# A change to a kernel

A Trainium2 kernel in raw Bass. Each change is traced through the code before it is run; then its result is given, and at the end why.

## The inputs

From the reference program:

~~~python
D_MODEL = 1024
BATCH = 1
SEQ = 512
DEPTH = 2
HEAD_DIM = 64
MEM_LEN = 256
NORM_EPS = 1e-6
Q_BLOCK = 128
NEG_INF = -1e30
FORCE_SCORE = 1e9
NSA_HEADS = 8
NSA_KV_HEADS = 2
NSA_GROUP = NSA_HEADS // NSA_KV_HEADS
NSA_CMP_LEN = 32
NSA_CMP_STRIDE = 16
NSA_SEL_LEN = 64
NSA_TOP_N = 8
NSA_WINDOW = 512
NSA_Q_BLOCK = 64
SWA_HEADS = 8
SWA_KV_HEADS = 2
SWA_GROUP = SWA_HEADS // SWA_KV_HEADS
SWA_WINDOW = 128
MLA_HEADS = 8
MLA_Q_RANK = 256
MLA_KV_RANK = 128
MLA_NOPE_DIM = 64
MLA_ROPE_DIM = 32
MLA_V_DIM = 64
ROPE_THETA = 10000.0
FOX_HEADS = 8
XA_HEADS = 4
N_BRANCH = 4
BRANCH_WIDTH = 512
D_FF = ((8 * D_MODEL + 3 * 256 - 1) // (3 * 256)) * 256
NSA_Q_COLS = NSA_HEADS * HEAD_DIM
NSA_KV_COLS = NSA_KV_HEADS * HEAD_DIM
SWA_Q_COLS = SWA_HEADS * HEAD_DIM
SWA_KV_COLS = SWA_KV_HEADS * HEAD_DIM
FOX_COLS = FOX_HEADS * HEAD_DIM
IN_COLS = sum(IN_SPLITS)
kernel_name = "hybrid_nsa_swa_mla_fox_gated_trunk"
~~~

The reference program's inputs, by name, type and shape:

~~~text
x: float32 [1, 512, 1024]
mem: float32 [1, 256, 1024]
positions: int32 [1, 512]
mix_norm_pre: float32 [2, 1024]
w_in: float32 [2, 1024, 4032]
nsa_cmp_w: float32 [2, 2, 32, 64, 64]
nsa_cmp_pe: float32 [2, 2, 32, 64]
swa_sinks: float32 [2, 8]
mla_q_norm: float32 [2, 256]
mla_w_q_up: float32 [2, 256, 768]
mla_kv_norm: float32 [2, 128]
mla_w_kv_up: float32 [2, 128, 1024]
fox_f_bias: float32 [2, 8]
w_branch: float32 [2, 4, 512, 1024]
w_gate: float32 [2, 4, 1024, 1024]
w_out: float32 [2, 1024, 1024]
mix_norm_post: float32 [2, 1024]
xa_norm_pre: float32 [2, 1024]
xa_mem_norm: float32 [2, 1024]
xa_w_q: float32 [2, 1024, 256]
xa_w_kv: float32 [2, 1024, 512]
xa_w_o: float32 [2, 256, 1024]
xa_norm_post: float32 [2, 1024]
ffn_norm_pre: float32 [2, 1024]
ffn_w_in: float32 [2, 1024, 5632]
ffn_w_out: float32 [2, 2816, 1024]
ffn_norm_post: float32 [2, 1024]
~~~

## The kernel

This version passes the check below. Parts that the changes do not touch are left out, as marked.

~~~python
import math
from contextlib import ExitStack
import concourse.bass as bass
import numpy as np
from concourse import mybir
from concourse.alu_op_type import AluOpType as ALU
F32 = mybir.dt.float32
F32R = mybir.dt.float32r
I32 = mybir.dt.int32
ACT = mybir.ActivationFunctionType
P = 128
S = 512
NT = S // P
D = 1024
KT = D // P
# ... lines 16 to 19 left out
HD = 64
H = 8
# ... lines 22 to 27 left out
ROT = 32
QR, KVR = 256, 128
BW = 512
# ... lines 31 to 34 left out
NO_SINK = 3e38
CREDIT = 2
RING = 4
_cols = np.cumsum([0, 512, 128, 128, 128, 128, 128, 128, 24, 512, 128, 128, 256, 128, 32, 512, 512, 512, 8]).tolist()
(C_NQ, C_NKC, C_NVC, C_NKS, C_NVS, C_NKW, C_NVW, C_NG, C_SQ, C_SK, C_SV,
# ... lines 40 to 45 stand in the diff
        out[name] = at
        at += n
    return out, at
UNITS = [("misc", 1), ("nsa", 10), ("gate0", 8), ("swa", 6), ("br0", 4), ("gate1", 8), ("mla", 3), ("br1", 4),
         ("qup", 2), ("kvup", 2), ("gate2", 8), ("br2", 4), ("fox", 12), ("gate3", 8), ("br3", 4), ("wout", 8),
         ("xq", 2), ("xkv", 4), ("xo", 2), ("ffin", 2 * FK), ("ffout", 3 * KT)]
UB, NU = offsets(UNITS)
CHUNKS = [("misc", 1), ("nsa", 10), ("cmp", 2), ("gate0", 8), ("swa", 6), ("br0", 8), ("gate1", 8), ("mla", 3),
          ("br1", 8), ("qup", 8), ("kvup", 8), ("gate2", 8), ("br2", 8), ("fox", 12), ("gate3", 8), ("br3", 8),
          ("wout", 8), ("xq", 2), ("xkv", 4), ("xo", 8), ("ffin", 2 * FK), ("ffout", KT)]
CB, NCH = offsets(CHUNKS)
PASSES = [("cmp", 8), ("sel", 8), ("win", 8), ("swa", 8), ("mla", 8), ("fox", 8), ("xa", XH)]
# ... lines 58 to 85 left out
RB, NRS = offsets(RESIDS)
# ... lines 87 to 91 left out
PJ_KV, PJ_N = 8, 16
# ... lines 93 to 101 left out
class Pass:
    def __init__(self, name, grouped=False, slopes=False, sink=False, gate=None, filler=(), heads=H):
        self.name, self.grouped, self.slopes, self.sink = name, grouped, slopes, sink
        self.gate, self.filler, self.heads = gate, filler, heads
# ... lines 106 to 116 left out
    def q_chunk(self, n):
        return SWA_AT[n] if self.name == "swa" else n
    def keys(self, i):
# ... lines 120 to 123 left out
        lo = max(i - 1, 0) if self.name == "swa" else 0
        return lo * P, (i + 1 - lo) * P
    def tiles(self, i):
        k0, w = self.keys(i)
        return (1, w) if w < P else (w // P, P)
    def slope(self, h):
# ... lines 130 to 136 stand in the diff
    def staged_at(self, n):
        span = self.steps // dict(ITEMS)[self.name]
        return 0 if n == 1 else span * (n - 1) + 1
def whole(name):
    return [(name, k) for k in range(dict(UNITS)[name])]
CMP = Pass("cmp", grouped=True, slopes=True, gate=0, filler=whole("gate0")[:5])
SEL = Pass("sel", grouped=True, slopes=True, gate=1, filler=whole("gate0")[5:] + whole("swa")[:2])
WIN = Pass("win", grouped=True, slopes=True, gate=2, filler=whole("swa")[2:])
SWA = Pass("swa", grouped=True, slopes=True, sink=True, filler=whole("gate1") + whole("mla"))
MLA = Pass("mla", filler=whole("gate2"))
FOX = Pass("fox", filler=whole("gate3"))
XA = Pass("xa", heads=XH)
def build(nc, x, mem, positions, mix_norm_pre, w_in, nsa_cmp_w, nsa_cmp_pe, swa_sinks, mla_q_norm, mla_w_q_up,
# ... lines 150 to 152 left out
    with ctx:
        def sb(name, shape, dt=F32, stack=ctx):
            return stack.enter_context(nc.sbuf_tensor(name, shape, dt))
        def sem(name):
            return ctx.enter_context(nc.semaphore(name))
# ... lines 158 to 164 left out
        ring = sb("ring", [P, RING, S])
        work, squares = ring[:, 0:2, :], ring[:, 2:4, :]
        ident = sb("ident", [P, P])
        ones = sb("ones", [P, P])
        dist = sb("dist", [P, (NT * (NT + 1) // 2) * P])
# ... lines 170 to 178 stand in the diff
        head_sink = sb("head_sink", [P, L * H, 2])
        head_now = sb("head_now", [P, H, 2])
        evac_scale = sb("evac_scale", [P, 2, 12])
        pick = sb("pick", [P, H], F32R)
        with ExitStack() as norms:
# ... lines 184 to 186 left out
        gate_tanh = sb("gate_tanh", [P, NT, 3 * H])
        coef = sb("coef", [P, 3, NT, H])
# ... lines 189 to 200 left out
        acc = [ctx.enter_context(nc.psum_tensor(f"acc{k}", [P, S], F32)) for k in range(2)]
# ... lines 202 to 204 left out
        with ExitStack() as st:
# ... lines 206 to 212 left out
            ang = sb("ang", [R_END, 3, S], stack=st)
            mem_ms = sb("mem_ms", [P, 3, MT], stack=st)
        with ExitStack() as st:
# ... lines 216 to 219 left out
            q_hi = sb("q_hi", [P, 2, S], F32R, st)
            q_lo = sb("q_lo", [P, 2, S], F32R, st)
            k_hi = sb("k_hi", [P, 2, S], F32R, st)
            k_lo = sb("k_lo", [P, 2, S], F32R, st)
# ... lines 224 to 227 left out
            with ExitStack() as mix:
                proj = sb("proj", [P, PJ_N, S], F32, mix)
# ... lines 230 to 239 left out
        block_in = [proj[:, c:c + 2, :].rearrange("p a b -> p (a b)").rearrange("p (l c) -> p l c", l=CMP_LEN)
                    for c in (14, 12)]
        m_f32 = wide_flat[:, 0:KT * M].rearrange("p (k m) -> p k m", k=KT)
        y_nsa = proj[:, 11:15, :]
        vc_feat = proj[:, 10, 0:NCP]
        logit, cum, exp_neg, softplus = (proj[0:H, 12 + n, :] for n in range(4))
        diag = squares[:, 0, :]
# ... lines 247 to 252 stand in the diff
        part_ready = sem("part_ready")
        acc_free = [sem(f"acc_free{k}") for k in range(2)]
        q_high = sem("q_high")
        qk_ready = sem("qk_ready")
        kg_high = sem("kg_high")
# ... lines 258 to 290 left out
        rope = sem("rope")
        rot_high = sem("rot_high")
# ... lines 293 to 309 left out
        s_far = sem("s_far")
        s_dist = sem("s_dist")
        s_masked = sem("s_masked")
        s_mem = sem("s_mem")
        s_mem_rstd = sem("s_mem_rstd")
# ... lines 315 to 320 stand in the diff
            w = ps.keys(i)[1]
            if ps is CMP:
                return dist_cmp[:, i, :]
            if ps is SWA:
# ... lines 325 to 327 left out
            if ps is XA:
# ... lines 329 to 332 left out
        def unit_at(l, u, j):
            return l * NU + 2 * j + u
# ... lines 335 to 340 left out
        def wait_chunk_read(eng, l, name, c):
            c += CB[name]
            wait_apart(eng, acc_free[c % 2], free_at(l, c, 1, 0) + 1)
        def wait_chunk(eng, l, name, k, j, n):
            q = SHAPE[name.rstrip("0123")][0]
            if n == q - 1:
                eng.wait_ge(w_used, unit_at(l, UB[name] + k, j) + 3)
            else:
                eng.wait_ge(part_ready, l * NPT + (2 * (q - 1)) * j + (PTB[name] + k * (q - 1) + n + 1))
        def units(eng, name, body, first=0, count=None):
            n = (dict(UNITS)[name] if count is None else count)
            if n // 2 > 1:
                with eng.Fori(0, n // 2) as j:
                    body(first, j)
                    body(first + 1, j)
            elif n // 2 == 1:
                body(first, 0)
# ... lines 358 to 365 stand in the diff
        block = ctx.enter_context(nc.Block())
        @block.sync
        def _(sp):
            sp.dma_start(x_tok, x[0].rearrange("(t p) d -> p t d", p=P)).then_inc(s_in, 16)
            sp.dma_start(mem_in[:, :, :], mem[0].rearrange("(t p) d -> p t d", p=P)).then_inc(s_in, 16)
            w_in_v = w_in.rearrange("l (k p) n -> l p k n", p=P)
            gate_v = w_gate.rearrange("l b (k p) n -> l b p k n", p=P)
            branch_v = w_branch.rearrange("l b (k p) n -> l b p k n", p=P)
            q_up_v = mla_w_q_up.rearrange("l (k p) n -> l p k n", p=P)
# ... lines 375 to 381 left out
            def slot(u, kts, cols):
                return w_f32[:, u % 2, 0:kts * cols].rearrange("p (k n) -> p k n", k=kts)
            def load(l, name, k, j, src, kts, cols):
                u = UB[name] + k
                sp.wait_ge(w_ready, unit_at(l, u, j) + 1)
                sp.dma_start(slot(u, kts, cols), src).then_inc(w_raw[u % 2], 16)
            sp.wait_ge(s_slot, 1)
            with sp.Fori(0, L) as l:
                u = UB["misc"]
                sp.wait_ge(w_ready, unit_at(l, u, 0) + 1)
                s3 = slot(u, KT, P)
                sp.dma_start(s3[:, :, R_R:R_END], w_in_v[l, :, :, C_MKR:C_FQ]).then_inc(w_raw[u % 2], 16)
# ... lines 394 to 399 stand in the diff
                    units(sp, name, body)
                def gate(b):
                    w_cols(gate_v[l, b], f"gate{b}", 0)
                def branch(b):
                    def body(k, j):
                        load(l, f"br{b}", k, j, branch_v[l, b, :, :, bass.ds(k * 256 + j * 512, 256)], BW // P, 256)
                    units(sp, f"br{b}", body)
                w_cols(w_in_v[l], "nsa", C_NQ)
                gate(0)
                w_cols(w_in_v[l], "swa", C_SQ)
                branch(0)
# ... lines 411 to 418 stand in the diff
                w_cols(w_in_v[l], "fox", C_FQ)
                gate(3)
                branch(3)
                w_cols(out_v[l], "wout", 0)
                w_cols(xq_v[l], "xq", 0)
                w_cols(xkv_v[l], "xkv", 0)
                units(sp, "xo", lambda k, j: load(l, "xo", k, j, xo_v[l, :, :, k * 512:(k + 1) * 512], 2, 512))
                units(sp, "ffin", lambda k, j: load(l, "ffin", k, j, ff_in_v[l, :, :, bass.ds(k * FF + j * P, P)],
                                                    KT, P))
                with sp.Fori(0, KT // 2) as c:
                    for half in range(2):
                        k0 = 0
                        for n, kts in enumerate(FF_UNITS):
                            load(l, "ffout", 3 * half + n, 3 * c,
                                 ff_out_v[l, :, k0:k0 + kts, bass.ds(c * (2 * P) + half * P, P)], kts, P)
                            k0 += kts
            for t in range(NT):
                sp.wait_ge(s_act, KT + 2 * (t + 1))
                sp.dma_start(out[0].rearrange("(t p) d -> p t d", p=P)[:, t, :], x_tok[:, t, :]).then_inc(s_out, 16)
            sp.wait_ge(s_out, 16 * NT)
        @block.gpsimd
        def _(pool):
            pool.sem_inc(summed, CREDIT)
            pool.memset(w_f32[:, 0, :], 0.0).then_inc(s_slot, 1)
            with nc.allow_non_contiguous_dma(reason="small inputs"):
# ... lines 444 to 456 left out
                pool.dma_start(head_sink[:, :, 1],
                               swa_sinks.rearrange("(o l) h -> o (l h)", o=1).to_broadcast([P, L * H])).then_inc(s_rows, 16)
# ... lines 459 to 475 left out
            pool.memset(evac_scale[:, 1, 0:4], -(HD ** -0.5)).then_inc(s_scale, 1)
            pool.wait_ge(s_scale, 1)
            for c in range(4):
                pool.memset(evac_scale[0:HD, 0, c:c + 1], -(HD ** -0.5) / CMP.slope(2 * c))
                pool.memset(evac_scale[HD:P, 0, c:c + 1], -(HD ** -0.5) / CMP.slope(2 * c + 1)).then_inc(s_scale, 1)
# ... lines 481 to 505 left out
            def power(l, name):
                for c in range(dict(NORMS)[name]):
                    sq = l * NSQ + (SQB[name] + c)
                    pool.wait_ge(squared, sq + 1)
                    if c == 0:
                        nc.gpsimd.tensor_tensor(square_sum[:, :], squares[:, 0, :], zero[:, 0:1].to_broadcast([P, S]),
                                                ALU.add).then_inc(summed, 1)
                    else:
                        pool.wait_ge(summed, sq + 2)
                        nc.gpsimd.tensor_tensor(square_sum[:, :], square_sum[:, :], squares[:, c % 2, :],
                                                ALU.add).then_inc(summed, 1)
# ... lines 517 to 543 left out
        def _(act):
            def split_high_part(l, u, j):
                act.wait_ge(w_raw[u % 2], raw_at(l, u, j))
                act.wait_ge(w_used, unit_at(l, u, j) + 1)
                nc.scalar.activation(w_hi[:, u % 2, :], w_f32[:, u % 2, :], ACT.Copy).then_inc(w_high, 1)
            def next_unit(l, name, k, j):
                split_high_part(l, UB[name] + k + 1, j)
            def evac(l, name, k, j, n, out_ap, in_ap=None, func=ACT.Copy, scale=1.0):
# ... lines 552 to 555 left out
                nc.scalar.activation(out_ap, src, func, scale=scale).then_inc(acc_free[c % 2], 1)
            def project(l, name, to, scale=1.0, table=None):
                q = SHAPE[name][0]
                def body(k, j):
                    next_unit(l, name, k, j)
                    for n in range(q):
                        by = scale if table is None else evac_scale[:, table, bass.ds(2 * j + k, 1)]
                        evac(l, name, k, j, n, to(k * q + n, 2 * q * j), scale=by)
                units(act, name, body)
            def square_chunk(l, name, c, src, scale=1.0):
# ... lines 566 to 569 left out
                nc.scalar.activation(squares[:, c % 2, :], src, ACT.Square, scale=scale).then_inc(squared, 1)
            def split_chunk(l, name, c, dst, src):
                act.wait_ge(split_in, l * NSI + (SIB[name] + c + 1))
                nc.scalar.activation(dst, src, ACT.Copy).then_inc(split_high, 1)
            def norm_split(l, name, before):
                act.wait_ge(w_used, unit_at(l, UB[before], 0) + 2)
                for c in range(KT):
                    split_chunk(l, name, c, h_hi[:, c, :], work[:, c % 2, :])
            def turn_high_part(l, name, n, k, dst, src):
                t = l * NTN + n + (TB[name] + k)
                act.wait_ge(turned, t + 3)
                nc.scalar.activation(dst, src, ACT.Copy).then_inc(turn_high, 1)
# ... lines 582 to 586 left out
            def attend(l, ps, values, key_chunk=None):
# ... lines 588 to 590 left out
                buf = proj_x if ps is XA else proj
                keys = {"cmp": NCP, "xa": M}.get(ps.name, S)
                def copy_filler(n):
# ... lines 594 to 596 left out
                    elif name == "swa":
                        evac(l, name, k, 0, 0, proj[:, SWA_AT[k], :], scale=evac_scale[:, 0, k:k + 1])
                    else:
                        evac(l, name, k, 0, 0, wide[:, k, :], func=ACT.Tanh, scale=0.5)
                def split_group_keys():
                    if ps is CMP:
                        wait_chunk_read(act, l, "cmp", 0)
                    act.wait_ge(scored, st + 4 * NT)
                    for kv in range(KVH):
                        for half in range(2):
                            src = kg32[:, kv, :] if ps is CMP else proj[kv * HD:(kv + 1) * HD, key_chunk, :]
                            ins = nc.scalar.activation(k_hi[half * HD:(half + 1) * HD, kv, 0:keys], src, ACT.Copy)
                    ins.then_inc(kg_high, 1)
                def stage(n):
# ... lines 611 to 617 stand in the diff
                        nc.scalar.activation(q_hi[:, n % 2, :], buf[:, ps.q_chunk(n), :], ACT.Copy).then_inc(q_high, 1)
                def probabilities(s):
                    h, i = divmod(s, NT)
                    w = ps.keys(i)[1]
                    act.wait_ge(biased, st + (s + 3))
# ... lines 623 to 625 left out
                    nc.scalar.activation(ring[:, s % RING, 0:w], ring[:, s % RING, 0:w], ACT.Exp,
                                         bias=neg_max[:, s % 4:s % 4 + 1], scale=-1.0,
                                         accum_out=row_sum[:, s % 4:s % 4 + 1]).then_inc(exped, 1)
                def high(s):
                    n, rows = ps.tiles(s % NT)
# ... lines 631 to 633 left out
                def out_high_part(h):
                    if ps is WIN:
                        if h % 2:
                            act.wait_ge(head_done, l * NHD + (HB[ps.name] + h + 3))
                            nc.scalar.activation(y_hi[:, h // 2, :], y_nsa[:, h // 2, :], ACT.Copy).then_inc(out_high, 1)
                    elif ps.gate is None:
                        act.wait_ge(applied, st + (4 * h + 6))
                        nc.scalar.activation(y_hi[h % 2 * HD:(h % 2 + 1) * HD, h // 2, :], o_acc[h % 2][0:HD, :],
                                             ACT.Copy).then_inc(out_high, 1)
# ... lines 643 to 648 left out
                for s in range(ps.steps + 6):
# ... lines 650 to 656 left out
                    for n, (name, k) in enumerate(ps.filler):
                        if ps.copied_at(n) == s:
                            copy_filler(n)
                        if ps.split_at(n) == s:
                            next_unit(l, name, k, 0)
                    late = 8 if ps is WIN else 6
# ... lines 663 to 669 stand in the diff
                square_chunk(l, nm, c, acc[ch % 2][:, :], scale)
                nc.scalar.activation(wide[:, c, :], acc[ch % 2][:, :], ACT.Copy, scale=scale).then_inc(acc_free[ch % 2], 1)
            for c in range(KT):
                act.wait_ge(s_pe, c + 2)
# ... lines 674 to 683 stand in the diff
                    act.wait_ge(s_act, KT)
                    square_chunk(l, "mix_pre", c, trunk[:, c, :])
                norm_split(l, "mix_pre", "misc")
                next_unit(l, "misc", 0, 0)
                evac(l, "misc", 0, 0, 0, narrow[:, :])
                project(l, "nsa", lambda c, r_: proj[:, bass.ds(r_ + c, 1), :], table=0)
                act.wait_ge(ng_turned, l + 1)
                act.wait_ge(s_act, KT)
                nc.scalar.activation(gate_tanh[:, :, :], SUMS[:, 0:NT * 3 * H].rearrange("p (t g) -> p t g", t=NT),
                                     ACT.Tanh, scale=0.5).then_inc(ng_tanh, 1)
# ... lines 694 to 697 left out
                attend(l, SWA, ("v_swa", 1, P, NT), PJ_K["swa"])
                branch(l, 1)
                wait_chunk_read(act, l, "mla", 1)
                wait_chunk_read(act, l, "mla", 2)
                for c in range(2):
                    square_chunk(l, "mlaq", c, proj[:, LATENT_AT[c], :])
                for c in range(2):
# ... lines 705 to 715 stand in the diff
                act.wait_ge(forget, l * 9 + 2)
                nc.scalar.activation(exp_neg, logit, ACT.Exp, scale=-1.0).then_inc(forget_act, 1)
                act.wait_ge(forget_act, l * 2 + 1)
                nc.scalar.activation(softplus, exp_neg, ACT.Ln, bias=1.0).then_inc(forget_act, 1)
                attend(l, FOX, ("v_fox", 4, P, NT))
                branch(l, 3)
                act.wait_ge(w_used, unit_at(l, UB["wout"], 0) + 2)
                for c in range(KT):
                    act.wait_ge(merged, l * NMG + (NMG - KT + c + 1))
                    nc.scalar.activation(h_hi[:, c, :], trunk[:, c, :], ACT.Copy).then_inc(split_high, 1)
                for c in range(KT):
                    next_unit(l, "wout", c, 0)
# ... lines 728 to 748 left out
                def ff(j, last=False):
# ... lines 750 to 753 left out
                    nc.scalar.activation(work[:, 0, :], acc[c % 2][:, :], ACT.Tanh, scale=0.5).then_inc(ff_tanh, 1)
                    next_unit(l, "ffin", 1, j)
                    act.wait_ge(acc_free[(c + 1) % 2], free_at(l, c + 1, 1, j) + 1)
                    nc.scalar.activation(a_hi[:, bass.ds(j, 1), :], work[:, 0, :], ACT.Copy).then_inc(split_high, 1)
                with act.Fori(0, FK) as j:
                    ff(j)
                for c in range(KT):
# ... lines 761 to 764 left out
                    act.wait_ge(w_used, unit_at(l, UB["ffout"] + 3 * c + 2, 0) + 3)
                    square_chunk(l, "ffn_post", c, acc[ch % 2][:, :])
                    nc.scalar.activation(wide[:, c, :], acc[ch % 2][:, :], ACT.Copy).then_inc(acc_free[ch % 2], 1)
            for n in range(2 * NT):
                act.wait_ge(s_pe, KT + 1 + n + 1)
                nc.scalar.activation(x_tok[:, n // 2, (n % 2) * S:(n % 2 + 1) * S], turn[n % 2][:, :],
                                     ACT.Copy).then_inc(s_act, 1)
        @block.tensor
        def _(pe):
# ... lines 774 to 778 left out
            def product(dst, lhs, rhs, n, count, last_sem=None, added=0):
# ... lines 780 to 782 left out
                if last_sem is not None and n == count - 1:
# ... lines 784 to 788 left out
            def unit_terms(l, name, k, j, n0, n1, rhs, free=S):
# ... lines 790 to 792 left out
                for n in range(n0, n1):
                    m, r = divmod(n, per)
                    c = CB[name] + k * q + m
                    if n == 0:
                        pe.wait_ge(w_ready, unit_at(l, u, j) + 3)
                    if r == 0:
                        pe.wait_ge(acc_free[c % 2], free_at(l, c, q, j))
                    cols = P if name == "misc" else q * width
# ... lines 801 to 831 left out
            def attend(l, ps, values):
# ... lines 833 to 838 left out
                def score(s):
                    h, i = divmod(s, NT)
                    k0, w = ps.keys(i)
                    item, slot, rows = ps.item(h)
# ... lines 843 to 888 left out
            def branch(l, b):
                if b == 0:
                    wait_apart(pe, nsa_out, l * 4 + 4)
                else:
                    wait_apart(pe, head_done, l * NHD + (HB[("swa", "mla", "fox")[b - 1]] + H + 2))
                units(pe, f"br{b}", lambda k, j: whole_unit(l, f"br{b}", k, j, y_rhs))
            def when_split(l, name, rhs):
                waited = set()
                def of_chunk(kt):
                    if kt not in waited:
                        pe.wait_ge(split_ready, l * NSP + (SPB[name] + kt + 1))
                    waited.add(kt)
                    return rhs(kt)
                return of_chunk
            def project(l, name, rhs=h_rhs, free=S, after=None):
                count = dict(UNITS)[name]
                if after is None:
                    units(pe, name, lambda k, j: whole_unit(l, name, k, j, rhs, free))
                    return
                whole_unit(l, name, 0, 0, when_split(l, after, rhs), free)
                if count > 1:
                    whole_unit(l, name, 1, 0, rhs, free)
                if count > 2:
                    with pe.Fori(0, count // 2 - 1) as j:
                        whole_unit(l, name, 2, j, rhs, free)
                        whole_unit(l, name, 3, j, rhs, free)
# ... lines 915 to 943 left out
            with pe.Fori(0, L) as l:
# ... lines 945 to 947 left out
                wait_chunk_read(pe, l, "misc", 0)
# ... lines 949 to 953 left out
                for cv in range(2):
# ... lines 955 to 959 left out
                    pe.wait_ge(acc_free[c % 2], free_at(l, c, 1, 0))
# ... lines 961 to 995 left out
                wait_chunk_read(pe, l, "kvup", 7)
# ... lines 997 to 999 left out
                wait_chunk_read(pe, l, "fox", 11)
# ... lines 1001 to 1020 left out
                for c in range(KT):
                    ch = CB["ffout"] + c
                    n = kt0 = 0
                    pe.wait_ge(acc_free[ch % 2], free_at(l, ch, 1, 0))
                    for k, kts in enumerate(FF_UNITS):
                        u = UB["ffout"] + 3 * c + k
                        pe.wait_ge(w_ready, unit_at(l, u, 0) + 3)
                        for kt in range(kts):
                            if c == 0:
                                pe.wait_ge(split_ready, l * NSP + (SPB["ffa"] + kt0 + kt + 1))
# ... lines 1031 to 1038 left out
            for n in range(2 * NT):
                t, half = divmod(n, 2)
# ... lines 1041 to 1047 left out
        def _(dve):
            dve.sem_inc(w_ready, CREDIT)
            dve.sem_inc(trunk_new, 1)
            dve.sem_inc(rope, 1)
            dve.sem_inc(acc_free[0], 1)
            dve.sem_inc(acc_free[1], 1)
# ... lines 1054 to 1056 left out
            def split_rest(l, u, j):
                dve.wait_ge(w_high, unit_at(l, u, j) + 1)
                nc.vector.tensor_tensor(w_lo[:, u % 2, :], w_f32[:, u % 2, :], w_hi[:, u % 2, :].bitcast(F32),
                                        ALU.subtract).then_inc(w_ready, 1)
            def next_unit(l, name, k, j):
                split_rest(l, UB[name] + k + 1, j)
            def gain(l, name, c):
                return gains[:, bass.ds(l * NG + (GB[name] + c), 1)]
            def rstd_rows(l, name, width):
                n = dict(NORMS)[name]
                dve.wait_ge(token_sums, l * NNORM + NB_OF[name] + 1)
                nc.vector.tensor_scalar(mean_sq[:, :], SUMS[:, 0:NT], 1.0 / width, EPS, ALU.mult,
                                        ALU.add).then_inc(ms_ready, 1)
                dve.wait_ge(rstd_ready, l * NNORM + NB_OF[name] + 1)
                nc.vector.tensor_tensor(diag.rearrange("p (t c) -> p t c", t=NT),
                                        ident[:, :].unsqueeze(1).to_broadcast([P, NT, P]),
                                        rstd[:, :].unsqueeze(2).to_broadcast([P, NT, P]), ALU.mult).then_inc(diag_ready, 1)
# ... lines 1074 to 1077 left out
            def norm(l, name, width, src, hi, lo):
                n = dict(NORMS)[name]
                rstd_rows(l, name, width)
                for c in range(n + 1):
                    if c < n:
                        if c > 1:
                            dve.wait_ge(split_ready, l * NSP + (SPB[name] + c - 1))
                        nc.vector.scalar_tensor_tensor(work[:, c % 2, :], src(c), gain(l, name, c), RBC[:, :], ALU.mult,
                                                       ALU.mult).then_inc(split_in, 1)
# ... lines 1087 to 1090 left out
            def add_to_trunk(l, name, phase):
                rstd_rows(l, name, D)
                wait_chunk_read(dve, l, phase, KT - 1)
                for c in range(KT + 1):
                    at = l * NRS + (RB[name] + c)
                    if c < KT:
                        if c > 1:
                            dve.wait_ge(trunk_new, at)
                        nc.vector.scalar_tensor_tensor(work[:, c % 2, :], wide[:, c, :], gain(l, name, c), RBC[:, :],
                                                       ALU.mult, ALU.mult).then_inc(scaled_out, 1)
                    if c > 0:
                        dve.wait_ge(scaled_out, at)
                        nc.vector.tensor_tensor(trunk[:, c - 1, :], trunk[:, c - 1, :], work[:, (c - 1) % 2, :],
                                                ALU.add).then_inc(trunk_new, 1)
# ... lines 1105 to 1108 left out
            def value_turns(l, name, count, rows, tiles):
                for n in range(count):
                    bank = turn[(TB[name] + n) % 2][0:rows, 0:tiles * P].rearrange("p (t f) -> p t f", t=tiles)
                    at = (slice(0, rows), slice(0, tiles), slice(n * P, (n + 1) * P))
                    turn_rest(l, name, 0, n, v_lo[at], bank, v_hi[at])
            def attend(l, ps, values, key_chunk=None):
                st = l * (4 * NHD) + 4 * HB[ps.name]
                items = dict(ITEMS)[ps.name]
                buf = proj_x if ps is XA else proj
                keys = {"cmp": NCP, "xa": M}.get(ps.name, S)
                def split_group_keys():
                    dve.wait_ge(kg_high, l * NKG + (KGB[ps.name] + 1))
                    own = [slice(0, HD) if ps is CMP else slice(kv * HD, (kv + 1) * HD) for kv in range(KVH)]
                    for kv in range(KVH):
                        src = kg32[:, kv, :] if ps is CMP else proj[own[kv], key_chunk, :]
                        ins = nc.vector.tensor_tensor(k_lo[own[kv], kv, 0:keys], src,
                                                      k_hi[own[kv], kv, 0:keys].bitcast(F32), ALU.subtract)
                    ins.then_inc(kg_low, 1)
                    dve.wait_ge(kg_low, l * NKG + (KGB[ps.name] + 1))
                    for kv in range(KVH):
                        other = slice(HD, P) if own[kv].start == 0 else slice(0, HD)
                        nc.vector.tensor_copy(k_lo[other, kv, 0:keys], k_lo[own[kv], kv, 0:keys].bitcast(F32))
                def stage(n):
                    dve.wait_ge(q_high, l * NIT + (IB[ps.name] + n + 1))
                    if ps is MLA:
                        nc.vector.tensor_tensor(k_lo[0:HD, n % 2, :], proj[0:HD, PJ_KV + n, :],
                                                k_hi[0:HD, n % 2, :].bitcast(F32), ALU.subtract)
# ... lines 1136 to 1143 stand in the diff
                    w = ps.keys(i)[1]
                    dve.wait_ge(turned, l * NTN + (TB[ps.name] + max(s - RING + CREDIT, 0) + 1))
                    due = dve.to_reg(st + (4 * NT + s + 1))
                    dve.wait_ge(s_masked, 3 * NT)
                    dve.wait_ge(scored, due)
                    nc.vector.tensor_tensor_reduce(
                        ring[:, s % RING, 0:w], scores[s % 2][:, 0:w], bias(ps, i), ps.slope(h),
                        head_now[:, h, 0:1] if ps.sink else NO_SINK, ALU.add, ALU.min,
                        neg_max[:, s % 4:s % 4 + 1]).then_inc(biased, 1)
                def divide(s):
                    h, i = divmod(s, NT)
                    c = slice(s % 4, s % 4 + 1)
                    dve.wait_ge(exped, st + (s + 1))
                    total = row_sum[:, c]
                    if ps.sink:
                        total = whole_sum[:, c]
                        nc.vector.tensor_tensor(total, row_sum[:, c], sink_exp[:, c], ALU.add).then_inc(sink_added, 1)
# ... lines 1161 to 1166 left out
                    if ps.gate is None:
                        nc.vector.tensor_scalar(p, p, over_sum[:, c], None, ALU.mult).then_inc(divided, 1)
                    else:
                        nc.vector.tensor_scalar(p, p, over_sum[:, c], coef[:, ps.gate, i, h:h + 1], ALU.mult,
                                                ALU.mult).then_inc(divided, 1)
                def out(h):
                    rows = slice(h % 2 * HD, (h % 2 + 1) * HD)
# ... lines 1174 to 1183 left out
                    else:
                        nc.vector.tensor_tensor(dst, src, dst, ALU.add).then_inc(head_done, 1)
                def nsa_rest(c):
                    dve.wait_ge(out_high, l * NOUT + (OB["nsa"] + c + 1))
# ... lines 1188 to 1196 left out
                for s in range(ps.steps + 6):
# ... lines 1198 to 1201 left out
                    if 2 <= s <= ps.steps + 1:
                        t = s - 2
                        n, rows = ps.tiles(t % NT)
# ... lines 1205 to 1216 left out
            def branch(l, b):
                def body(k, j):
                    next_unit(l, f"br{b}", k, j)
                    for n in range(2):
                        c = CB[f"br{b}"] + 2 * k + n
                        i = 4 * j + 2 * k + n
                        wait_chunk(dve, l, f"br{b}", k, j, n)
# ... lines 1224 to 1226 left out
                        else:
                            dst = work[:, n, :]
                        nc.vector.scalar_tensor_tensor(dst, wide[:, bass.ds(i, 1), :], 1.0, acc[c % 2][:, :], ALU.add,
                                                       ALU.mult).then_inc(acc_free[c % 2], 1)
                        if b > 0:
                            dve.wait_ge(acc_free[c % 2], free_at(l, c, 2, j) + 1)
                            m = trunk[:, bass.ds(i, 1), :]
                            nc.vector.tensor_tensor(m, m, dst, ALU.add).then_inc(merged, 1)
# ... lines 1235 to 1251 stand in the diff
            nc.vector.tensor_copy(gains[:, :], turn[0][:, 0:L * NG]).then_inc(s_dve, 1)
            nc.vector.tensor_copy(cmp_pe[:, :], turn[0][:, P:P + L * 2 * CMP_LEN]).then_inc(s_dve, 1)
            dve.wait_ge(s_angle, 1)
            r = slice(R_R, R_END)
            nc.vector.tensor_copy(ang[r, 0, :], scores[0][r, :]).then_inc(s_dve, 1)
            dve.wait_ge(s_const, 7)
            nc.vector.tensor_scalar(head_sink[:, :, 0], head_sink[:, :, 1], -1.0, None, ALU.mult)
            for b in range(0, P, 32):
                nc.vector.tensor_copy(pick[b:b + H, :], ident[b:b + H, b:b + H])
            for i in range(NT):
# ... lines 1262 to 1268 left out
                nc.vector.scalar_tensor_tensor(far, far, -1.0, far, ALU.mult, ALU.max).then_inc(s_dist, 1)
                dve.wait_ge(s_far, 2 * i + 2)
                nc.vector.scalar_tensor_tensor(far_cmp, far_cmp, -1.0, far_cmp, ALU.mult, ALU.max).then_inc(s_dist, 1)
# ... lines 1272 to 1279 left out
            nc.vector.tensor_scalar(mem_ms[:, 1, :], mem_ms[:, 0, :], 1.0 / D, EPS, ALU.mult, ALU.add).then_inc(s_mem, 1)
            dve.wait_ge(s_mem_rstd, 1)
            for t in range(MT):
                nc.vector.tensor_scalar(mem_in[:, t, :], mem_in[:, t, :], mem_ms[:, 2, t:t + 1], None,
                                        ALU.mult).then_inc(s_mem, 1)
# ... lines 1285 to 1289 left out
            for many in (4096.0, 1.0):
                dve.wait_ge(s_dve, n)
                nc.vector.tensor_scalar(t, a, 1.0 / (TWO_PI * many), MAGIC, ALU.mult, ALU.add).then_inc(s_dve, 1)
# ... lines 1293 to 1295 left out
                for part in two_pi_parts():
                    dve.wait_ge(s_dve, n)
                    nc.vector.scalar_tensor_tensor(a, t, -part * many, a, ALU.mult, ALU.add).then_inc(s_dve, 1)
# ... lines 1299 to 1302 left out
            nc.vector.scalar_tensor_tensor(t, a, -1.0, a, ALU.mult, ALU.max).then_inc(s_dve, 1)
            dve.wait_ge(s_dve, n + 2)
            nc.vector.tensor_scalar(t, t, -1.0, math.pi / 2, ALU.mult, ALU.add).then_inc(s_reduced, 1)
            with dve.Fori(0, L) as l:
                split_rest(l, 0, 0)
                h_norm(l, "mix_pre")
# ... lines 1309 to 1315 stand in the diff
                for cv in range(2):
                    src = proj[:, PJ_K["cmp"] + cv, :]
                    for n in range(2):
                        nc.vector.tensor_copy(block_in[cv][:, n * CMP_STRIDE:(n + 1) * CMP_STRIDE, 0:NC],
                                              src[:, n * CMP_STRIDE:n * CMP_STRIDE + NC * CMP_STRIDE].rearrange(
# ... lines 1321 to 1323 left out
                for cv in range(2):
                    c = CB["cmp"] + cv
                    dve.wait_ge(part_ready, l * NPT + (cv + 1))
                    if cv == 0:
# ... lines 1328 to 1331 left out
                        ins.then_inc(acc_free[c % 2], 1)
                    else:
                        nc.vector.tensor_scalar(vc_feat[:, 0:NC], acc[c % 2][:, 0:NC], acc[c % 2][:, NC:NCP], None,
                                                ALU.add).then_inc(acc_free[c % 2], 1)
                dve.wait_ge(ng_tanh, l + 1)
                for h in range(3):
                    ins = nc.vector.tensor_scalar(coef[:, h, :, :], gate_tanh[:, :, h:3 * H:3], 0.5, 0.5, ALU.mult, ALU.add)
                ins.then_inc(ng_coef, 1)
                dve.wait_ge(ng_coef, l * 2 + 1)
                nc.vector.tensor_tensor(coef[:, 0, :, :], coef[:, 0, :, :],
                                        row_sees[:, :].unsqueeze(2).to_broadcast([P, NT, H]), ALU.mult).then_inc(ng_coef, 1)
# ... lines 1343 to 1345 left out
                branch(l, 0)
                attend(l, SWA, ("v_swa", 1, P, NT), PJ_K["swa"])
                dve.sem_inc(sink_added, 4 * (NHD - HB["mla"]))
                branch(l, 1)
# ... lines 1350 to 1364 stand in the diff
                project(l, "fox")
                at = l * 9
                nc.vector.tensor_scalar(cum, narrow[R_F:R_F + H, :], f_bias[:, bass.ds(l, 1)], None,
                                        ALU.add).then_inc(forget, 1)
                dve.wait_ge(forget, at + 1)
                nc.vector.scalar_tensor_tensor(logit, cum, -1.0, cum, ALU.mult, ALU.max).then_inc(forget, 1)
                dve.wait_ge(forget, at + 2)
# ... lines 1372 to 1374 left out
                dve.wait_ge(forget, at + 4)
                nc.vector.tensor_tensor(logit, cum, softplus, ALU.subtract).then_inc(forget, 1)
                dve.wait_ge(forget, at + 5)
                nc.vector.tensor_tensor_scan(cum, logit, logit, 0.0, ALU.add, ALU.bypass).then_inc(forget, 1)
                dve.wait_ge(forget, at + 6)
                for b in range(0, P, 2 * 32):
                    nc.vector.tensor_copy(cum_rows[b:b + H, :], cum).then_inc(forget, 1)
                dve.wait_ge(forget, at + 8)
# ... lines 1383 to 1395 left out
                for c in range(KT + 1):
                    if c < KT:
                        dve.wait_ge(split_ready, l * NSP + (SPB["mem"] + c - 1))
                        nc.vector.tensor_scalar(work[:, c % 2, 0:M], m_f32[:, c, :], gain(l, "mem", c), None,
                                                ALU.mult).then_inc(split_in, 1)
# ... lines 1401 to 1409 left out
                def ff(j):
# ... lines 1411 to 1413 left out
                    nc.vector.scalar_tensor_tensor(work[:, 0, :], work[:, 0, :], 1.0, acc[c % 2][:, :], ALU.add,
                                                   ALU.mult).then_inc(acc_free[c % 2], 1)
                    next_unit(l, "ffin", 1, j)
                    wait_chunk(dve, l, "ffin", 1, j, 0)
                    dve.wait_ge(acc_free[c % 2], free_at(l, c, 1, j) + 1)
                    nc.vector.scalar_tensor_tensor(work[:, 0, :], work[:, 0, :], 0.5, acc[(c + 1) % 2][:, :], ALU.mult,
                                                   ALU.mult).then_inc(acc_free[(c + 1) % 2], 1)
# ... lines 1421 to 1446 left out
~~~

## The check

Each version is built for the chip and then run in the instruction-level simulator with its race detector on. The run must end, and the outputs must be finite and agree with the reference within bounds. A version can fail by a data race, a semaphore race, a deadlock, NaN or inf, wrong values, a read of memory that it has not written, or a refusal by the build. The simulator fills memory that was never written with NaN and refuses most reads of bytes that still belong to an earlier tile. The race detector takes semaphore waits and drains, with what follows from them, as order. Queue order serves between TensorE's matmuls and transposes, except in the row-tile case below; on another engine it does not order a compute instruction's write after an earlier compute instruction's read, whatever the distance. It also counts as data races, when nothing orders them, two engines on one PSUM bank and 32-partition quadrant, reads included; two matmuls from different row tiles of one tiling mode into one bank and quadrant; and two Pool instructions in which different Q7 cores both read or both write the same 16 partitions, the cores being counted from each operand's start partition. A wait on an engine's compute instruction covers its earlier compute instructions. Most reads of SBUF or PSUM bytes last written under another tensor's name are refused, padding included.

## Change 1, to the kernel above

~~~diff
--- before.py
+++ after.py
@@ -40,6 +40,7 @@
  C_MQ, C_MKV, C_MKR, C_FQ, C_FK, C_FV, C_FF, IN_COLS) = _cols
 R_F, R_G, R_R = 0, 32, 64
 R_END = R_R + ROT
+TURNED = slice(R_R, P)
 def offsets(parts):
     at, out = 0, {}
     for name, n in parts:
@@ -130,7 +131,7 @@
         return 2.0 ** -(h + 1) if self.slopes else 1.0
     def item(self, h):
         if self.name == "mla":
-            return h, h % 2, slice(0, HD + ROT)
+            return h, h % 2, slice(0, P)
         return h // 2, (h // 2) % 2, slice(h % 2 * HD, (h % 2 + 1) * HD)
     def key_slot(self, h):
         return h // (H // KVH) if self.grouped else self.item(h)[1]
@@ -170,9 +171,8 @@
         dist_swa = sb("dist_swa", [P, NT, 2 * P])
         dist_cmp = sb("dist_cmp", [P, NT, NCP])
         mask = sb("mask", [P, S])
-        cos = sb("cos", [R_END, S])
-        sin = sb("sin", [R_END, S])
-        narrow = sb("narrow", [R_END, S])
+        cos_sin = sb("cos_sin", [P, S])
+        narrow = sb("narrow", [P, S])
         gains = sb("gains", [P, L * NG])
         cmp_pe = sb("cmp_pe", [P, L * 2 * CMP_LEN])
         f_bias = sb("f_bias", [H, L])
@@ -247,6 +247,7 @@
         SUMS, RBC = scores[0], scores[1]
         w_raw = [sem(f"w_raw{k}") for k in range(2)]
         misc_raw = sem("misc_raw")
+        turned_raw = sem("turned_raw")
         w_high = sem("w_high")
         w_ready = sem("w_ready")
         w_used = sem("w_used")
@@ -315,6 +316,7 @@
         s_mem_turned = sem("s_mem_turned")
         s_mem_out = sem("s_mem_out")
         s_out = sem("s_out")
+        s_table = sem("s_table")
         def off(i):
             return i * (i + 1) // 2 * P
         def bias(ps, i):
@@ -358,8 +360,8 @@
                 body(first + 1, 0)
             if n % 2:
                 body(first + n - 1, 0)
-        SHAPE = {"misc": (1, KT, R_END), "nsa": (1, KT, P), "swa": (1, KT, P), "mla": (1, KT, P), "fox": (1, KT, P),
-                 "gate": (1, KT, P), "br": (2, BW // P, P), "qup": (4, QR // P, HD + ROT), "kvup": (4, KVR // P, P),
+        SHAPE = {"misc": (1, KT, P), "nsa": (1, KT, P), "swa": (1, KT, P), "mla": (1, KT, P), "fox": (1, KT, P),
+                 "gate": (1, KT, P), "br": (2, BW // P, P), "qup": (4, QR // P, P), "kvup": (4, KVR // P, P),
                  "wout": (1, KT, P), "xq": (1, KT, P), "xkv": (1, KT, P), "xo": (4, XH * HD // P, P),
                  "ffin": (1, KT, P)}
         FF_UNITS = [8, 8, FK - 16]
@@ -394,6 +396,8 @@
                 with nc.allow_non_contiguous_dma(reason="narrow projections"):
                     sp.dma_start(s3[:, :, R_F:R_F + H], w_in_v[l, :, :, C_FF:IN_COLS]).then_inc(misc_raw, 16)
                     sp.dma_start(s3[:, :, R_G:R_G + 3 * H], w_in_v[l, :, :, C_NG:C_SQ]).then_inc(misc_raw, 16)
+                    for to, c in ((R_END, C_MKR + ROT // 2), (R_END + ROT // 2, C_MKR)):
+                        sp.dma_start(s3[:, :, to:to + ROT // 2], w_in_v[l, :, :, c:c + ROT // 2]).then_inc(misc_raw, 16)
                 def w_cols(view, name, c0):
                     def body(k, j):
                         load(l, name, k, j, view[:, :, bass.ds(c0 + k * P + j * (2 * P), P)], KT, P)
@@ -411,8 +415,19 @@
                 gate(1)
                 w_cols(w_in_v[l], "mla", C_MQ)
                 branch(1)
-                w = 4 * (HD + ROT)
-                units(sp, "qup", lambda k, j: load(l, "qup", k, j, q_up_v[l, :, :, k * w:(k + 1) * w], QR // P, w))
+                for k in range(2):
+                    u = UB["qup"] + k
+                    sp.wait_ge(w_ready, unit_at(l, u, 0) + 1)
+                    heads = slot(u, QR // P, 4 * P).rearrange("p k (h c) -> p k h c", h=4)
+                    cols = q_up_v[l, :, :, k * 4 * (HD + ROT):(k + 1) * 4 * (HD + ROT)].rearrange(
+                        "p k (h c) -> p k h c", h=4)
+                    with nc.allow_non_contiguous_dma(reason="rotary halves, exchanged"):
+                        for kt in range(QR // P):
+                            for to, c in ((HD + ROT, HD + ROT // 2), (HD + 3 * ROT // 2, HD)):
+                                sp.dma_start(heads[:, kt, :, to:to + ROT // 2],
+                                             cols[:, kt, :, c:c + ROT // 2]).then_inc(turned_raw, 16)
+                        sp.dma_start(heads[:, 0, :, 0:HD + ROT], cols[:, 0, :, :]).then_inc(turned_raw, 16)
+                        sp.dma_start(heads[:, 1, :, 0:HD + ROT], cols[:, 1, :, :]).then_inc(w_raw[u % 2], 16)
                 units(sp, "kvup", lambda k, j: load(l, "kvup", k, j, kv_up_v[l, :, :, k * 512:(k + 1) * 512], 1, 512))
                 gate(2)
                 branch(2)
@@ -611,7 +626,7 @@
                     act.wait_ge(scored, st + (4 * NT + span * (n - 1)))
                     if ps is MLA:
                         nc.scalar.activation(k_hi[0:HD, n % 2, :], proj[0:HD, PJ_KV + n, :], ACT.Copy)
-                        nc.scalar.activation(q_hi[0:HD + ROT, n % 2, :], proj[0:HD + ROT, n, :], ACT.Copy).then_inc(q_high, 1)
+                        nc.scalar.activation(q_hi[:, n % 2, :], proj[:, n, :], ACT.Copy).then_inc(q_high, 1)
                     else:
                         if not ps.grouped:
                             nc.scalar.activation(k_hi[:, n % 2, 0:keys], buf[:, PJ_K[ps.name] + n, 0:keys], ACT.Copy)
@@ -663,7 +678,13 @@
                     if s >= late and (s - late) % 4 == 0 and (s - late) // 4 < ps.heads:
                         out_high_part((s - late) // 4)
             def branch(l, b):
-                units(act, f"br{b}", lambda k, j: next_unit(l, f"br{b}", k, j))
+                if b == 1:
+                    for k in range(4):
+                        if k == 3:
+                            act.wait_ge(turned_raw, l * 160 + 80)
+                        next_unit(l, "br1", k, 0)
+                else:
+                    units(act, f"br{b}", lambda k, j: next_unit(l, f"br{b}", k, j))
             def out_chunk(l, name, k, j, n, scale, nm, c):
                 ch = CB[name] + c
                 wait_chunk(act, l, name, k, j, n)
@@ -674,10 +695,10 @@
                 nc.scalar.activation(trunk[:, c, :], turn[(c + 1) % 2][:, :], ACT.Copy).then_inc(s_act, 1)
             act.wait_ge(s_reduced, 1)
             r = slice(R_R, R_END)
-            nc.scalar.activation(sin[r, :], ang[r, 0, :], ACT.Sin)
-            nc.scalar.activation(cos[r, :], ang[r, 1, :], ACT.Sin)
+            nc.scalar.activation(cos_sin[R_END:P, :], ang[r, 0, :], ACT.Sin)
+            nc.scalar.activation(cos_sin[r, :], ang[r, 1, :], ACT.Sin).then_inc(s_table, 1)
             with act.Fori(0, L) as l:
-                act.wait_ge(misc_raw, l * 32 + 32)
+                act.wait_ge(misc_raw, l * 64 + 64)
                 split_high_part(l, 0, 0)
                 for c in range(KT):
                     act.wait_ge(trunk_new, l * NRS + 1)
@@ -705,11 +726,19 @@
                     split_chunk(l, "mlaq", c, y_hi[:, c, :], work[:, c % 2, :])
                 square_chunk(l, "mlakv", 0, proj[:, LATENT_AT[2], :])
                 split_chunk(l, "mlakv", 0, y_hi[:, 2, :], work[:, 0, :])
-                project(l, "qup", lambda c, r_: proj[0:HD + ROT, c, :], scale=-(HD + ROT) ** -0.5)
+                for k in range(2):
+                    if k == 0:
+                        act.wait_ge(turned_raw, l * 160 + 160)
+                    next_unit(l, "qup", k, 0)
+                    for n in range(4):
+                        c = 4 * k + n
+                        act.wait_ge(rope, l * 12 + (6 + c))
+                        nc.scalar.activation(proj[0:HD, c, :], acc[(CB["qup"] + c) % 2][0:HD, :], ACT.Copy,
+                                             scale=-(HD + ROT) ** -0.5).then_inc(acc_free[(CB["qup"] + c) % 2], 1)
                 project(l, "kvup", lambda c, r_: proj[:, PJ_KV + c, :])
-                act.wait_ge(rope, l * 36 + 37)
+                act.wait_ge(rope, l * 12 + 5)
                 for e in range(2):
-                    nc.scalar.activation(k_hi[HD:HD + ROT, e, :], narrow[R_R:R_END, :], ACT.Copy).then_inc(rot_high, 1)
+                    nc.scalar.activation(k_hi[HD:P, e, :], narrow[TURNED, :], ACT.Copy).then_inc(rot_high, 1)
                 attend(l, MLA, ("v_mla", 4, P, NT))
                 branch(l, 2)
                 project(l, "fox", lambda c, r_: proj[:, bass.ds(r_ + c, 1), :], table=1)
@@ -1136,8 +1165,7 @@
                     elif not ps.grouped:
                         nc.vector.tensor_tensor(k_lo[:, n % 2, 0:keys], buf[:, PJ_K[ps.name] + n, 0:keys],
                                                 k_hi[:, n % 2, 0:keys].bitcast(F32), ALU.subtract)
-                    rows = slice(0, HD + ROT if ps is MLA else P)
-                    nc.vector.tensor_tensor(q_lo[rows, n % 2, :], buf[rows, ps.q_chunk(n), :], q_hi[rows, n % 2, :].bitcast(F32),
+                    nc.vector.tensor_tensor(q_lo[:, n % 2, :], buf[:, ps.q_chunk(n), :], q_hi[:, n % 2, :].bitcast(F32),
                                             ALU.subtract).then_inc(qk_ready, 1)
                 def bias_scores(s):
                     h, i = divmod(s, NT)
@@ -1235,17 +1263,28 @@
                 units(dve, f"br{b}", body)
             def project(l, name):
                 units(dve, name, lambda k, j: next_unit(l, name, k, j))
-            def rotate(l, n, rows_of):
-                at = l * 36 + (4 * n + 1)
-                r = slice(R_R, R_END)
-                half = ROT // 2
+            def rotate_key(l):
+                at = l * 12 + 1
+                dve.wait_ge(s_table, 1)
                 wait_apart(dve, rope, at)
-                nc.vector.stream_shuffle(work[r, 0, :], rows_of, list(range(half, ROT)) + list(range(half))).then_inc(rope, 1)
-                nc.vector.tensor_tensor(work[r, 1, :], rows_of, cos[r, :], ALU.mult).then_inc(rope, 1)
+                nc.vector.tensor_tensor(work[TURNED, 0, :], narrow[TURNED, :], cos_sin[TURNED, :],
+                                        ALU.mult).then_inc(rope, 1)
                 dve.wait_ge(rope, at + 1)
-                nc.vector.tensor_tensor(work[r, 0, :], work[r, 0, :], sin[r, :], ALU.mult).then_inc(rope, 1)
+                nc.vector.tensor_copy(work[R_R:R_END, 1, :], work[R_END:P, 0, :]).then_inc(rope, 1)
+                dve.wait_ge(rope, at + 2)
+                nc.vector.tensor_tensor(narrow[R_R:R_END, :], work[R_R:R_END, 0, :], work[R_R:R_END, 1, :],
+                                        ALU.add).then_inc(rope, 1)
                 dve.wait_ge(rope, at + 3)
-                nc.vector.tensor_tensor(rows_of, work[r, 0, :], work[r, 1, :], ALU.add).then_inc(rope, 1)
+                nc.vector.tensor_copy(narrow[R_END:P, :], narrow[R_R:R_END, :]).then_inc(rope, 1)
+            def rotated_queries(l):
+                for k in range(2):
+                    next_unit(l, "qup", k, 0)
+                    for n in range(4):
+                        c = 4 * k + n
+                        wait_chunk(dve, l, "qup", k, 0, n)
+                        nc.vector.scalar_tensor_tensor(proj[TURNED, c, :], acc[(CB["qup"] + c) % 2][TURNED, :],
+                                                       -(HD + ROT) ** -0.5, cos_sin[TURNED, :], ALU.mult,
+                                                       ALU.mult).then_inc(rope, 1)
             dve.wait_ge(s_rows, 16 * (2 * len(GAINS) + KVH + 4))
             nc.vector.tensor_copy(pos_row[:, :], pos_int[:, :]).then_inc(s_dve, 1)
             dve.wait_ge(s_pe, 1)
@@ -1309,7 +1348,7 @@
                 project(l, "misc")
                 project(l, "nsa")
                 wait_chunk_read(dve, l, "misc", 0)
-                rotate(l, 0, narrow[r, :])
+                rotate_key(l)
                 nc.vector.memset(kg32[:, :, NC:NCP], 0.0)
                 nc.vector.memset(vc_feat[:, NC:NCP], 0.0)
                 wait_chunk_read(dve, l, "nsa", 9)
@@ -1350,15 +1389,11 @@
                 wait_chunk_read(dve, l, "mla", 2)
                 norm(l, "mlaq", QR, lambda c: proj[:, LATENT_AT[c], :], lambda c: y_hi[:, c, :], lambda c: y_lo[:, c, :])
                 norm(l, "mlakv", KVR, lambda c: proj[:, LATENT_AT[2], :], lambda c: y_hi[:, 2, :], lambda c: y_lo[:, 2, :])
-                project(l, "qup")
+                rotated_queries(l)
                 project(l, "kvup")
-                wait_chunk_read(dve, l, "qup", 7)
-                for h in range(H):
-                    rotate(l, 1 + h, proj[r, h, :])
                 for e in range(2):
                     dve.wait_ge(rot_high, l * 2 + (e + 1))
-                    dve.wait_ge(rope, l * 36 + 37)
-                    nc.vector.tensor_tensor(k_lo[HD:HD + ROT, e, :], narrow[r, :], k_hi[HD:HD + ROT, e, :].bitcast(F32),
+                    nc.vector.tensor_tensor(k_lo[HD:P, e, :], narrow[TURNED, :], k_hi[HD:P, e, :].bitcast(F32),
                                             ALU.subtract)
                 attend(l, MLA, ("v_mla", 4, P, NT))
                 branch(l, 2)
~~~

### Trace

1. Hunks in order.
- `TURNED = slice(64, 128)` is added. The MLA `item` rows become 0:128.
- `cos` and `sin` become one `cos_sin` [P, S], and `narrow` grows to 128 rows.
- Semaphores `turned_raw` and `s_table` are added.
- `SHAPE` gives misc and qup a width of 128.
- sync: two more misc DMAs go on `misc_raw`. Each qup unit is now six DMAs, five on `turned_raw` and one on `w_raw[u % 2]`.
- scalar: MLA staging covers all rows of q. `branch` 1 is unrolled with a wait on `turned_raw`. The tables go into `cos_sin`. The `misc_raw` count is 64 per layer. The qup evacuation is split, and the rotated key is copied as 64 rows.
- vector: q_lo covers all rows. `rotate` is replaced by `rotate_key` and `rotated_queries`, and the rope count is 12 per layer.

2. Space and shapes. Three [96, S] tensors become two [P, S]. A tensor reserves its bytes on every partition, so SBUF shrinks by 2048 bytes per partition. `slot(u, 2, 512)` is 1024 columns, the same as `slot(u, KT, P)`. No overflow.

3. Do the exchanged columns give the right product? For misc, columns 96:112 take C_MKR+16.. and 112:128 take C_MKR... For qup, 96:112 take column 80.. and 112:128 take 64... So rows 96:128 hold the exchanged halves. The old code formed x·cos + exchanged(x)·sin, with the signed angle rows in `ang[r, 0]`. The new `cos_sin` has cos in 64:96 and sin in 96:128. The key rows sum to k_rot, which is copied to 96:128. The query keeps q·cos and q'·sin apart, and the 128-row contraction gives (q·cos + q'·sin)·k_rot. The algebra agrees.

4. misc loading. Four DMAs put 4·16 = 64 on `misc_raw`, two old and two new, and `act.wait_ge(misc_raw, l * 64 + 64)` asks for all of them. Layer 1 loads the slot only after layer 0 has long been split, so no later increment can fill the count. Unloaded columns such as 8:32 were zeroed by Pool's memset behind `s_slot`, or hold earlier finite weights. Closed.

5. rope counts. It starts at 1. In layer 0, at = 1; the multiply gives 2, the copy (wait 2) 3, the add (wait 3) 4, the last copy (wait 4) 5. Queries c = 0..7 give 6..13. ScalarE waits for 6+c, which is 6 at c = 0, 9 at c = 3 and 13 at c = 7. Layer 1 starts at 12+1 = 13 and ends at 25. These counts agree. The add writes `narrow[64:96]` after the multiply that read it is complete, by the wait for 3.

6. PSUM in qup. VectorE reads rows 64:128 of acc, ScalarE rows 0:64 of the same bank. The quadrants differ, and ScalarE also waits on rope. TensorE gets the bank back only from ScalarE's `acc_free`, which follows VectorE's read through that wait. The first VectorE read stands behind `wait_chunk(dve, ...)`. Closed.

7. Operands. The VectorE multiply starts both SBUF inputs at partition 64. The moves 96→64 and 64→96 span 32 rows and have one tensor input each. The add has both inputs at 64. ScalarE writes `cos_sin[96:128]` from `ang[64:96]`; the second table write carries `s_table`, which covers the first. VectorE waits for `s_table` before the first use. No hang pattern with differing input quadrants appears.

8. Key copy. `act.wait_ge(rope, l * 12 + 5)` comes after ScalarE has already waited for 12l+13 in the query loop, so `narrow[96:128]` is written. `k_lo` waits `rot_high`, which follows that wait. Closed.

9. Does the unrolled branch change which unit is split? Four units were k = 0, 1 with j = 0, 1, and `unit_at` gives 2j+u. With j = 0 and k = 0..3 the units are the same. At k = 3, `next_unit(l, "br1", 3, 0)` splits qup unit 0, behind `act.wait_ge(turned_raw, l * 160 + 80)`.

10. Which increments can be in `turned_raw` at that wait? Each unit puts 5·16 = 80, and each layer 160. The threshold 80 means unit 0 only if unit 1's DMAs cannot be outstanding. Let U be the sequence number of qup unit 0 in the stream.
- sync issues U when `w_ready >= U + 1`, and U+1 when `w_ready >= U + 2`.
- `dve.sem_inc(w_ready, CREDIT)` puts 2 there first, so U+2 is reached once units 0..U-1 are split.
- Unit U-1 is br1 unit 3, split by `next_unit(l, "br1", 2, 0)`, one trip before the wait.

The issue of qup unit 1 therefore needs nothing from unit 0: neither its split nor its arrival. Its five `turned_raw` DMAs can be in flight beside unit 0's five.

11. Does anything else order them? Both sets come from the same queue, but the Trainium skill's "DMA: Bandwidth & Descriptors" page says that completion is not FIFO per issuing engine, and that two DMAs in flight sharing a semaphore can let an intermediate count pass before the earlier one has landed. Unit 0's `w_raw[0]` DMA is sixth in order, and ScalarE waits for it only after the wait on `turned_raw`. With unit 0 at 64 and unit 1 at 16, the wait for 80 is met while a piece of slot 0 is missing. The old `w_raw` pair avoids this: two loads on one slot's semaphore are two units apart, and the later needs the earlier unit's split.

12. The second wait, `l * 160 + 160`, asks for the layer's whole total. The next layer's qup loads come long after it, so that one is sound. Only the half-way threshold is ambiguous, in both layers (80 and 240).

13. Weighing. The arithmetic, counters, banks and operands hold. The fault is the wait for 80 with ten DMAs able to feed one semaphore. The forecast is a semaphore race at `turned_raw`.

Verdict before the run: it fails with a semaphore race (chance of passing: 8 in 100).

### Result

The version failed with a semaphore race.

~~~text
SemaphoreRace: SP (I-354) increments semaphore 103:turned_raw from 80 to 96 and is not ordered after Activation (I-3008)'s wait for it >= 80, which can be met by SP (I-323) (incremented it to 16), SP (I-328) (incremented it to 32), SP (I-333) (incremented it to 48), SP (I-338) (incremented it to 64), SP (I-341) (incremented it to 80) and also by SP (I-328) (incremented it to 32), SP (I-333) (incremented it to 48), SP (I-338) (incremented it to 64), SP (I-341) (incremented it to 80) and this update: on hardware the wait may pass after either.
~~~

## Trying a fix

Steps 10 and 11 found this: I-3008 is ScalarE's wait for 80, I-323 to I-341 are qup unit 0's five increments, and I-354 is unit 1's increment that can replace I-323. The repair gives each unit its own semaphore, counting 80 per layer.

~~~diff
--- before.py
+++ after.py
@@ -248,5 +248,5 @@
         w_raw = [sem(f"w_raw{k}") for k in range(2)]
         misc_raw = sem("misc_raw")
-        turned_raw = sem("turned_raw")
+        turned_raw = [sem(f"turned_raw{k}") for k in range(2)]
         w_high = sem("w_high")
         w_ready = sem("w_ready")
@@ -426,6 +426,6 @@
                             for to, c in ((HD + ROT, HD + ROT // 2), (HD + 3 * ROT // 2, HD)):
                                 sp.dma_start(heads[:, kt, :, to:to + ROT // 2],
-                                             cols[:, kt, :, c:c + ROT // 2]).then_inc(turned_raw, 16)
-                        sp.dma_start(heads[:, 0, :, 0:HD + ROT], cols[:, 0, :, :]).then_inc(turned_raw, 16)
+                                             cols[:, kt, :, c:c + ROT // 2]).then_inc(turned_raw[k], 16)
+                        sp.dma_start(heads[:, 0, :, 0:HD + ROT], cols[:, 0, :, :]).then_inc(turned_raw[k], 16)
                         sp.dma_start(heads[:, 1, :, 0:HD + ROT], cols[:, 1, :, :]).then_inc(w_raw[u % 2], 16)
                 units(sp, "kvup", lambda k, j: load(l, "kvup", k, j, kv_up_v[l, :, :, k * 512:(k + 1) * 512], 1, 512))
@@ -682,5 +682,5 @@
                     for k in range(4):
                         if k == 3:
-                            act.wait_ge(turned_raw, l * 160 + 80)
+                            act.wait_ge(turned_raw[0], l * 80 + 80)
                         next_unit(l, "br1", k, 0)
                 else:
@@ -729,5 +729,5 @@
                 for k in range(2):
                     if k == 0:
-                        act.wait_ge(turned_raw, l * 160 + 160)
+                        act.wait_ge(turned_raw[1], l * 80 + 80)
                     next_unit(l, "qup", k, 0)
                     for n in range(4):
~~~

Each wait now asks for the whole total of its own semaphore, 80 in layer 0 and 160 in layer 1. The next layer's increments depend on later splits, so they follow both waits. One more semaphore is used, and both waits keep their places before the split of their slot. The remaining risk is a fault in the left-out lines, in the evacuation of the wider misc chunk or the row split of proj, which the stopped run may have hidden. Chance of passing: 83 in 100.

The patched version passed the check.

The run confirms that no semaphore race, data race or wrong value is left for the checker; the patched version was not run on a chip. The patch cures the fault: each wait asks for all that its own semaphore can have received by then. It gives up no overlap and no part of the change, since unit 1 may still load beside unit 0, and costs one more semaphore. `misc_raw` already waits for its whole total and needs no mending.

## Why change 1 failed

The rule that decides the case is in the Trainium skill's "DMA: Bandwidth & Descriptors" page: completion is not FIFO per issuing engine, so when two DMAs in flight share a semaphore, a wait for an intermediate count can pass before the earlier one has landed. Where a wait counts DMA increments, an increment that it did not count is safe only when it is ordered after that wait or after the increments that the wait counted. Before the change each qup unit was one DMA on `w_raw[u % 2]`, and that semaphore's next load needed the earlier unit's split. On a chip ScalarE could pass the wait for 80 with bytes missing, though its split also waits for `w_raw[0]`; not run.

The trace in hindsight. The forecast was right, and by the real cause. Steps 10 and 11 decided it: the first gives the issue condition for unit 1, the second the missing completion order. The example in step 11, 64 from unit 0 and 16 from unit 1, is the second of the two sets in the message. The patched version's pass settles, for the checker, the rope counts of step 5, the shared banks of step 6 and the key copy of step 8. The signs of the table rows in step 3 rested partly on left-out lines that fill `ang`; the outputs now agree with the reference within bounds. No second fault showed.

To carry over. When DMAs into more than one buffer increment one semaphore, check for each wait whether an increment that it does not count is ordered neither after the wait nor after the increments that it counts. If so, give each buffer in flight its own semaphore, or add the missing order.
